# A change to a kernel

A Trainium2 kernel in raw Bass. Each change is traced through the code before it is run; then its result is given, and at the end why.

## The inputs

From the reference program:

~~~python
D_MODEL = 1024
BATCH = 1
SEQ = 256
DEPTH = 1
DEC_BATCH = 8
DEC_SEQ = 1
PAST_LEN = 1024
PAGE_SIZE = 128
HEAD_DIM = 64
D_ATTN = D_MODEL // 2
N_HEADS = D_ATTN // HEAD_DIM
N_KV_HEADS = N_HEADS // 4
GROUP = N_HEADS // N_KV_HEADS
WINDOW = 128
ATTN_BLOCK = 128
ROT_DIM = HEAD_DIM // 4
ROPE_THETA = 500000.0
D_RNN = D_MODEL - D_ATTN
N_RNN_BLOCKS = 8
RNN_BLOCK_W = D_RNN // N_RNN_BLOCKS
CONV_WIDTH = 4
LRU_C = 8.0
D_MIX = D_ATTN + D_RNN
KV_W = N_KV_HEADS * HEAD_DIM
D_IN = D_ATTN + 2 * KV_W + 2 * D_RNN
N_EXPERTS = 32
TOP_K = 4
D_FF_EXPERT = D_MODEL
SWIGLU_LIMIT = 7.0
SWIGLU_ALPHA = 1.702
MOE_BLOCK = 128
EPS = 1e-6
kernel_name = "hymba_swa_sink_rglru_moe_step"
~~~

The reference program's inputs, by name, type and shape:

~~~text
x_prompt: float32 [1, 256, 1024]
x_sample: float32 [8, 1, 1024]
cache_k: float32 [1, 8, 128, 2, 64]
cache_v: float32 [1, 8, 128, 2, 64]
state_conv: float32 [1, 8, 3, 512]
state_h: float32 [1, 8, 512]
g_mix_norm: float32 [1, 1024]
w_in: float32 [1, 1024, 1792]
g_q_norm: float32 [1, 64]
g_k_norm: float32 [1, 64]
attn_sinks: float32 [1, 8]
conv_w: float32 [1, 4, 512]
conv_b: float32 [1, 512]
w_lru_a: float32 [1, 8, 64, 64]
b_lru_a: float32 [1, 8, 64]
w_lru_x: float32 [1, 8, 64, 64]
b_lru_x: float32 [1, 8, 64]
lru_lambda: float32 [1, 512]
g_attn_out: float32 [1, 512]
g_rnn_out: float32 [1, 512]
w_out: float32 [1, 1024, 1024]
g_ffn_norm: float32 [1, 1024]
w_router: float32 [1, 1024, 32]
b_router: float32 [1, 32]
w_gate_up: float32 [1, 32, 1024, 2048]
b_gate_up: float32 [1, 32, 2048]
w_down: float32 [1, 32, 1024, 1024]
b_down: float32 [1, 32, 1024]
~~~

## The kernel

This version passes the check below. Parts that the changes do not touch are left out, as marked.

~~~python
from contextlib import ExitStack
import concourse.bass as bass
from concourse import mybir
F32 = mybir.dt.float32
I32 = mybir.dt.int32
U32 = mybir.dt.uint32
ALU = mybir.AluOpType
ACT = mybir.ActivationFunctionType
AX = mybir.AxisListType.X
P = 128
D = 1024
KT = D // P
NP_ = 256
NS = 8
T = NP_ + NS
NT = 3
ROWS = (P, P, NS)
# ... lines 18 to 20 left out
NC = 4
# ... lines 22 to 32 left out
PIECE = 4 * FF
# ... lines 34 to 44 left out
CONST_GROUPS = [[("ident", 128)],
                [("ind10", 50), ("rot", 128), ("cos", T), ("sin", T), ("mask", 256)],
                [("diag", NS), ("mean", 1), ("valid", 1)],
                [("selb", 2 * 64), ("slot", CAP), ("iota", E), ("tok", NT)],
                [("tri", P), ("ones", P), ("same", P), ("trq", P)]]
# ... lines 50 to 52 left out
def hybrid_layer(nc, a, o):
    ctx = ExitStack()
    with ctx:
# ... lines 56 to 60 left out
        mem = sb("mem", [P, SLOTS * PIECE + EXTRA])
# ... lines 62 to 65 left out
        small = beyond(64, 64)
# ... lines 67 to 69 left out
        gm = beyond(212, KT)
        gateT = beyond(0, T)[0:E, :]
        x_row = beyond(264, NT * D).rearrange("p (i n) -> p i n", i=NT)
        xg = x_row[:, 2, :]
        xq = beyond(3336, D // 4)
# ... lines 75 to 80 left out
        def cc(name, p0=0, p1=P):
            return beyond(*coff[name])[p0:p1, :]
        ident = cc("ident")
        w_in = mem[:, 6 * PIECE:6 * PIECE + KT * D_IN].rearrange("p (k n) -> p k n", k=KT)
        hT_t = mem[:, SLOTS * PIECE - 2048:SLOTS * PIECE - 2048 + KT * T]
        hT = hT_t.rearrange("p (k t) -> p k t", k=KT)
        oT = hT_t[:, 1024:2080].rearrange("p (c t) -> p c t", c=NC)
# ... lines 88 to 90 left out
        yg = xc
# ... lines 92 to 95 left out
        wr = beyond(11564, KT * E).rearrange("p (k e) -> p k e", k=KT)
        brt = beyond(11820, E)
        qbd = beyond(11852, NS * 8).rearrange("p (b h) -> p b h", b=NS)
# ... lines 99 to 102 left out
        ps = ctx.enter_context(nc.psum_tensor("ps", [P, 8, 512], F32))
# ... lines 104 to 110 left out
        sq_f = late(PIECE, D // 2)
        xqT = late(PIECE + 512, 2 * P).rearrange("p (h m) -> p h m", h=2)
        k_rows = vT[:, 0:2 * P].rearrange("p (n d) -> p n d", n=2)
        WIDE = D + 3
        xn_row = beyond(3948, 2 * WIDE).rearrange("p (i n) -> p i n", i=2)
        xnq = beyond(3948 + 2 * WIDE, D // 4 + 3)
        idxg = beyond(6264, 3)
        gft = beyond(6268, KT)
# ... lines 119 to 125 left out
        xT_t = beyond(7900, KT * P)
        xT = xT_t.rearrange("p (k t) -> p k t", k=KT)
# ... lines 128 to 139 left out
        actT_first = xg[:, DG:D].rearrange("p (j t) -> p j t", j=4)
        OUTER_PAIR = [(odd, j) for odd in range(2) for j in range(GU)] + [(odd, GU + h) for odd in range(2) for h in range(2)]
        w_out = [slot[3 - half].rearrange("p (c n) -> p c n", c=NC) for half in range(2)]
# ... lines 143 to 150 stand in the diff
        sqq = scr[:, 0:5 * T].rearrange("p (c t) -> p c t", c=5)
        p1_sb = scr[:, 0:2048].rearrange("p (h k) -> p h k", h=8)
        p0_sb = scr[:, 2048:3072].rearrange("p (h k) -> p h k", h=8)
        sq_a = scr[:, 0:NC * T].rearrange("p (c t) -> p c t", c=NC)
        sq_as = scr[:, 1100:1100 + P]
        pT = scr[:, 3072:6144].rearrange("p (g n) -> p g n", g=6)
        kc = scr[:, 6144:7168].rearrange("p (b n) -> p b n", b=NS)
        vc = scr[:, 7168:8192].rearrange("p (b n) -> p b n", b=NS)
        kcT = kc
        s_sb = scr[0:64, 6144:6273]
        s_nT = scr[:, 6280:6344]
        s_pT = scr[:, 6344:6408]
        s_dT = scr[0:NS, 6408:6472]
        s_dg = scr[0:64, 6472:6480]
        st0 = scr[0:3, 6480:6992]
        st1 = x_row[0:NS, 2, 0:512]
        st2 = x_row[0:9, 2, 512:1024]
        rs_a, rs_r = smx[:, 0, 0:NT], smx[:, 1, 0:NT]
# ... lines 169 to 172 left out
        s_x = [sem(f"x_landed{i}") for i in range(NT)]
        s_win = [sem(f"win_landed{k}") for k in range(KT)]
        s_slot = [sem(f"slot_landed{j}") for j in range(SLOTS)]
        s_bgu = [sem(f"gu_bias_landed{j}") for j in range(2)]
# ... lines 177 to 183 stand in the diff
                 "sc_t", "sc_cp", "sc_tr", "s_rd", "s_neg", "s_exp", "s_pn", "s_ptr", "s_pcp", "s_pv",
                 "kr_tr", "krow_cp", "st_tr", "st_cp", "out_a", "xmid_a", "out_r", "xq_in", "xq", "xq_tr",
                 "xq_cp", "xmid", "wr_g", "xn1", "ss_f", "ms_f", "rstd_f",
                 "xnt_tr", "xnt_cp", "xnt_cp2", "logit", "topd", "tope", "mask", "posd", "ovd", "gt_tr", "gt_cp")
        S = {n: sem(n) for n in names}
# ... lines 189 to 199 left out
        w_dn = a["w_down"].rearrange("l e k n -> (l e k) n")
        bgu_v = a["b_gate_up"].rearrange("l e (h n c) -> n (l e h) c", h=2, n=2)
        GBANK = (0, 2, 3, 4, 5, 0, 2, 3)
# ... lines 203 to 208 stand in the diff
            def up(s, k=1):
                n[s.name] = n.get(s.name, 0) + k
                return n[s.name]
            return up
        @block.sync
        def _(sp):
            xp = a["x_prompt"].rearrange("b t d -> (b t) d")
            xsm = a["x_sample"].rearrange("b t d -> (b t) d")
            for i in range(2):
                sp.dma_start(x_row[:, i, :], xp[P * i:P * i + P, :]).then_inc(s_x[i], 16)
            sp.dma_start(x_row[0:NS, 2, :], xsm).then_inc(s_x[2], 16)
            sp.dma_start(ident, a["const"][:, 0:P]).then_inc(s_id, 16)
            sp.dma_start(v0, a["g_mix_norm"].rearrange("l (k p) -> (l k) p", p=P)).then_inc(s_id, 16)
# ... lines 222 to 225 left out
            for r0, n, src in ((R_CONV, 24, a["state_conv"][0].rearrange("b j c -> (b j) c")),
                               (R_H0, NS, a["state_h"][0]), (R_CW, 4, a["conv_w"][0]), (R_CB, 1, a["conv_b"]),
# ... lines 228 to 236 left out
            sp.dma_start(v2[2:2 + KT, :], a["g_ffn_norm"].rearrange("l (k p) -> (l k) p", p=P)).then_inc(s_vrow, 16)
            for k in range(4, KT):
# ... lines 239 to 242 left out
            def load_piece(s, e, j):
                if j < GU:
                    src = w_gu[bass.ds(e * D + j * 2 * P, 2 * P), :].rearrange("(p t) n -> p t n", t=2)
# ... lines 246 to 255 left out
            sp.dma_start(w_out[1], a["w_out"][0, DG:D, :].rearrange("(c p) n -> p c n", p=P)).then_inc(s_wout_r, 16)
            for i in range(2):
                load_first(i)
            sp.wait_ge(S["proj"], 14)
# ... lines 260 to 267 left out
            sp.wait_ge(S["out_a"], 5)
# ... lines 269 to 274 left out
                    sp.dma_start(b_gu[odd][n], bgu_v[n][2 * odd:2 * odd + 2, :]).then_inc(s_bgu[odd], 16)
            sp.dma_start(tokens, a["tokens"][:, :]).then_inc(s_tok, 16)
            sp.dma_start(gft.rearrange("p (k t) -> p k t", t=2),
                         a["g_ffn_norm"][0].rearrange("(k p t) -> p k t", p=P, t=2)).then_inc(s_gf, 16)
            sp.wait_ge(S["out_r"], 5)
            load_first(2)
            sp.wait_ge(S["logit"], NT)
            load_first(9)
            turn = ROUND * 2 * PIECES
            with sp.Fori(0, 2) as u:
                for n in range(turn):
# ... lines 286 to 317 left out
            for j in range(4):
                sp.dma_start(o["y_sample"][:, 0, 256 * j:256 * j + 256],
                             xq[32 * j:32 * j + NS, :]).then_inc(s_out, 16)
            for i in range(2):
                for h in range(2):
                    sp.wait_ge(m_add, ADDS * n_over + (done + 5 + 2 * i + h))
                    sp.sem_inc(sp_passed, 1)
                    sp.dma_start(yp[P * i:P * i + P, 512 * h:512 * h + 512],
                                 x_row[:, i, 512 * h:512 * h + 512]).then_inc(s_out, 16)
# ... lines 327 to 331 left out
        def _(pool):
            up = counter()
            def then(ins, name=None):
                s = S[name] if name else s_pool
                n = up(s)
                ins.then_inc(s, 1)
# ... lines 338 to 344 stand in the diff
                    pool.dma_start(bd[64 * j:64 * j + 64, n, :, 64 * j:64 * j + 64],
                                   w[0].rearrange("(c j) i o -> j i c o", j=2)[j]).then_inc(s_bd, 16)
            pool.wait_ge(s_win[3], 16)
# ... lines 348 to 352 left out
            for b in range(NS):
                pool.dma_start(sink_s[8 * b:8 * b + 8, :],
                               a["attn_sinks"].rearrange("l h -> h l")).then_inc(s_misc, 16)
            pool.wait_ge(s_zero, 4)
            for j in range(4):
                pool.dma_start(xq[32 * j:32 * j + NS, :],
# ... lines 359 to 365 left out
            def convolve(c):
                pool.wait_ge(S["proj_cp"], c + 1)
# ... lines 368 to 373 left out
            def per_channel(r):
                return vec[:, :, r:r + 1].to_broadcast([P, NC, NS])
            pool.wait_ge(s_misc, 16 * 11)
            pool.wait_ge(S["ht_cp"], 9)
            then(pool.tensor_tensor(wr[:, :, :], wr[:, :, :], vg[:, 2:2 + KT, None].to_broadcast([P, KT, E]), ALU.mult),
                 "wr_g")
# ... lines 380 to 388 left out
            pool.wait_ge(S["v_cp"], 1)
            pool.dma_start(o["new_v_prompt"][0, 0].rearrange("w k d -> w (k d)"), kv_new[:, 1, :]).then_inc(s_kout, 16)
            pool.dma_start(o["new_v_sample"][0, :, 127].rearrange("b k d -> b (k d)"),
                           kv_new[0:NS, 2, :]).then_inc(s_kout, 16)
# ... lines 393 to 397 left out
            pool.dma_start(o["new_k_sample"][0, :, 127].rearrange("b k d -> b (k d)"),
                           k_rows[0:NS, 1, :]).then_inc(s_kout, 16)
            def sum_squares(n, sq, sqs):
# ... lines 401 to 403 left out
                then(pool.tensor_copy(sqs.rearrange("p (j s) -> p j s", s=NS),
                                      sq[:, 0, None, NP_:T].to_broadcast([P, P // NS, NS])), "sum_o")
# ... lines 406 to 411 left out
            pool.memset(chosen, 0.0).then_inc(s_zero, 1)
        @block.scalar
        def _(act):
            up = counter()
            def then(ins, name=None):
                s = S[name] if name else s_act
                n = up(s)
                ins.then_inc(s, 1)
                act.wait_ge(s, n)
            def square_x(i):
                act.wait_ge(s_x[i], 16)
                then(act.activation(xn_dump[0:ROWS[i], :], x_row[0:ROWS[i], i, :], ACT.Square,
                                    accum_out=small[0:ROWS[i], i:i + 1]), "ss_x")
            def root_x(k):
                i = SEQ[k]
                act.wait_ge(S["ms_x"], k + 1)
                then(act.activation(small[0:ROWS[i], 8 + i:9 + i], small[0:ROWS[i], 4 + i:5 + i], ACT.Sqrt), "rstd_x")
            xn_dump = scr[:, 512:512 + D]
            act.wait_ge(s_zero, 1)
            then(act.activation(small[0:1, 63:64], xe[0:1, 0, 0:1], ACT.Sqrt))
            for i in SEQ:
# ... lines 433 to 440 stand in the diff
            act.wait_ge(S["proj"], 6)
            then(act.activation(vT[:, :], ps[:, 7, 0:T], ACT.Copy), "v_ev")
            act.wait_ge(S["ivqk"], 1)
            then(act.activation(st10, st10, ACT.Sqrt), "rsqk")
            act.wait_ge(S["lam_in"], 1)
            then(act.activation(small[:, 20:24], small[:, 16:20], ACT.Exp, scale=-1.0), "lamexp")
            def evacuate_x(c):
                act.wait_ge(S["proj"], c + 7)
                if c == 0:
                    act.wait_ge(s_zero, 1)
                src = ps[:, (c + 1) % 2, 0:T]
                then(act.activation(xs[:, c, :], src[:, NP_:T], ACT.Copy))
                then(act.activation(xe[:, c, 3:3 + NP_], src[:, 0:NP_], ACT.Copy), "proj_cp")
            def copy_kc(half):
                act.wait_ge(S["kc_tr"], half + 1)
                then(act.activation(kcT[:, 4 * half:4 * half + 4, :],
                                    ps[:, 0, :].rearrange("p (b n) -> p b n", b=4), ACT.Copy), "kc_cp")
            def exps(n, pt):
                act.wait_ge(S["neg_m"], n + 1)
                for h in range(8):
                    act.activation(pt[:, h, :], pt[:, h, :], ACT.Exp, scale=SCALE,
                                   bias=smx[:, 1, 8 * n + h:8 * n + h + 1],
                                   accum_out=smx[:, 2, 8 * n + h:8 * n + h + 1]).then_inc(s_act, 1)
# ... lines 464 to 467 left out
            act.wait_ge(S["v_tr"], 1)
            then(act.activation(kv_new[:, 0:2, :], ps[:, 7, 0:256].rearrange("p (b n) -> p b n", b=2), ACT.Copy))
            then(act.activation(kv_new[0:NS, 2, :], ps[0:NS, 7, 256:384], ACT.Copy), "v_cp")
# ... lines 471 to 477 left out
            then(act.activation(s_nT[:, :], ps[:, 6, 0:64], ACT.Copy), "sc_cp")
            evacuate_x(3)
            act.wait_ge(S["s_neg"], 1)
            then(act.activation(s_sb[:, :], s_sb[:, :], ACT.Exp, scale=SCALE, bias=small[0:64, 33:34],
                                accum_out=small[0:64, 34:35]))
            then(act.activation(small[0:64, 35:36], sink_s[:, :], ACT.Exp, bias=small[0:64, 33:34]), "s_exp")
            act.wait_ge(S["st_tr"], 1)
            then(act.activation(st0, ps[0:3, 2, :], ACT.Copy), "st_cp")
            act.wait_ge(S["st_tr"], 2)
            then(act.activation(st1, ps[0:NS, 3, :], ACT.Copy), "st_cp")
            act.wait_ge(S["kr_tr"], 1)
            then(act.activation(k_rows[:, 0, :], ps[:, 7, 0:128], ACT.Copy))
            then(act.activation(k_rows[0:NS, 1, :], ps[0:NS, 7, 128:256], ACT.Copy), "krow_cp")
            def copy_p(g):
                act.wait_ge(S["p_tr"], g + 1)
                then(act.activation(pT[:, g, :], ps[:, 2 + g, :], ACT.Copy), "p_cp")
            def gate(n):
                c, x = n // 2, n % 2
                act.wait_ge(S["gate"], n + 1)
                then(act.activation((uT if x else rT)[:, c, :], ps[:, GBANK[n], 0:T], ACT.Tanh, scale=0.5,
                                    bias=small[:, 56 + 4 * x + c:57 + 4 * x + c]), "gate_s")
# ... lines 499 to 501 left out
            then(act.activation(s_pT[:, :], ps[:, 1, 0:64], ACT.Copy))
            then(act.activation(s_dT[:, :], ps[0:NS, 1, 128:192], ACT.Copy), "s_pcp")
            copy_p(4)
            act.wait_ge(S["lam_in"], 2)
            def square_o(n):
                act.wait_ge(S["o_cp"], n + 1)
                then(act.activation(sq_a[:, :, P * n:P * n + P], ps[:, 6 + n, :].rearrange("p (c t) -> p c t", c=NC),
                                    ACT.Square), "sq_o")
# ... lines 510 to 516 left out
            act.wait_ge(S["o_cp"], 3)
            then(act.activation(sq_a[:, :, NP_:T], osum[:, :, :], ACT.Square), "sq_o")
# ... lines 519 to 524 left out
            for c in range(NC):
                act.wait_ge(S["u2"], c + 1)
                then(act.activation(tq[:, c, :], tq[:, c, :], ACT.Sqrt, scale=0.25), "us")
            act.wait_ge(S["y_cp"], 4)
            then(act.activation(yT[:, :, :], yT[:, :, :], ACT.Gelu_apprx_tanh), "gelu")
            act.wait_ge(S["iv_o"], 1)
# ... lines 531 to 540 stand in the diff
                                    accum_out=small[:, 36 + 8 * i + n:37 + 8 * i + n]), "ss_f")
            def root_f(k):
                i = RSEQ[k]
                act.wait_ge(S["ms_f"], k + 1)
                then(act.activation(small[:, 40 + i:41 + i], small[:, 40 + i:41 + i], ACT.Sqrt), "rstd_f")
            def copy_f(i, half):
                act.wait_ge(S["xnt_tr"], 2 * i + half + 1)
                then(act.activation(hT[:, 4 * half:4 * half + 4, P * i:P * i + P],
                                    ps[:, ((6, 7), (2, 3))[i][half], :].rearrange("p (k t) -> p k t", k=4), ACT.Copy),
                     "xnt_cp")
# ... lines 551 to 554 left out
            def scale_f(i):
                dst, src = (xnq[:, 0:D // 4], xq[:, :]) if i == 2 else (xn_row[:, i, 0:D], x_row[:, i, :])
                then(act.activation(dst, src, ACT.Copy, scale=small[:, 40 + i:41 + i]), "xn1")
            act.wait_ge(S["ms_o"], 2)
            square_f(0, 0)
            square_f(0, 1)
            copy_f(0, 0)
# ... lines 562 to 574 stand in the diff
            exp_top(1)
            exp_top(2)
            def copy_rows(g, half):
                act.wait_ge(m_xg, 2 * g + (half + 1))
                act.activation(xg[:, 512 * half:512 * half + 512].rearrange("p (b n) -> p b n", b=2), ps[:, 4 + 2 * half:6 + 2 * half, 0:256],
                               ACT.Copy).then_inc(m_xr, 1)
            def copy_x(g, half):
                act.wait_ge(m_xtr, 2 * g + (half + 1))
                for j in range(4):
                    kt = 4 * half + j
                    act.activation(xT[:, kt, :], ps[:, XBANK[half], P * j:P * j + P], ACT.Copy,
# ... lines 586 to 589 left out
            def copy_act(q, dst=actT):
                act.wait_ge(m_atr, q + 1)
                act.activation(dst[:, :, :], ps[:, 3, :].rearrange("p (j t) -> p j t", j=4),
                               ACT.Copy).then_inc(m_aT, 1)
# ... lines 594 to 623 left out
            act.activation(gateT, ps[0:E, 0, 0:T], ACT.Copy).then_inc(S["gt_cp"], 1)
# ... lines 625 to 634 left out
            act.activation(y_sb[1][64:128, :], ps[64:128, 3, :], ACT.Copy).then_inc(m_ysb, 1)
# ... lines 636 to 646 left out
        def _(dve):
            up = counter()
            def then(ins, name=None):
                s = S[name] if name else s_dve
                n = up(s)
                ins.then_inc(s, 1)
                dve.wait_ge(s, n)
            def inv(dst, src, scale):
                then(dve.tensor_scalar(dst, src, scale, EPS, ALU.mult, ALU.add))
            def mean_x(k):
                i = SEQ[k]
                dve.wait_ge(S["ss_x"], k + 1)
                r = slice(0, ROWS[i])
                inv(small[r, 4 + i:5 + i], small[r, i:i + 1], 1.0 / D)
                then(dve.reciprocal(small[r, 4 + i:5 + i], small[r, 4 + i:5 + i]), "ms_x")
            def diag(k):
                i = SEQ[k]
                dve.wait_ge(S["rstd_x"], k + 1)
                r = slice(0, ROWS[i])
                then(dve.tensor_scalar(diag_x[i][r, 0:ROWS[i]], ident[r, 0:ROWS[i]], small[r, 8 + i:9 + i], None,
                                       ALU.mult), "diag")
# ... lines 668 to 684 stand in the diff
            then(dve.tensor_copy(vecg[:, :], ps[:, 1, 0:NC * N_VROWS + 10]), "ht_cp")
            lam = vec[:, :, R_LAM]
            z, w, w2, acc = small[:, 20:24], small[:, 44:48], small[:, 48:52], small[:, 52:56]
# ... lines 688 to 694 left out
            for n in range(5):
                dve.wait_ge(S["sqqk"], n + 1)
                then(dve.tensor_scalar(qk[:, n, :], ps[:, 2 + n, 0:T], vg[:, n // 4:n // 4 + 1], None, ALU.mult), "qn")
            dve.wait_ge(s_con, 64)
            cosb = cc("cos")[:, None, :].to_broadcast([P, 5, T])
            sinb = cc("sin")[:, None, :].to_broadcast([P, 5, T])
            dve.wait_ge(S["msqk"], 1)
            then(dve.tensor_scalar(st10, ps[0:10, 0, 0:T], EPS, None, ALU.add))
            then(dve.reciprocal(st10, st10), "ivqk")
            then(dve.tensor_tensor(sqq[:, :, :], qk[:, :, :], cosb, ALU.mult))
            dve.wait_ge(S["rotd"], 1)
            then(dve.tensor_tensor(qk[:, :, :], ps[:, 2:7, 0:T], sinb, ALU.mult), "sin")
# ... lines 707 to 709 left out
            dve.wait_ge(s_zero, 3)
# ... lines 711 to 713 left out
            maskb = cc("mask")[:, None, :].to_broadcast([P, 8, 256])
# ... lines 715 to 752 left out
            then(dve.tensor_scalar(small[:, 28:32], acc, -LRU_C / 2, None, ALU.mult), "sp")
            dve.wait_ge(S["sc_tr"], 1)
            then(dve.tensor_tensor(s_dg[:, :], ps[0:64, 6, 64:72], cc("diag", 0, 64), ALU.mult))
# ... lines 756 to 762 left out
            def y_copy(c):
                dve.wait_ge(S["proj"], c + 11)
                then(dve.tensor_copy(yT[:, c, :], ps[:, (c + 1) % 2, 0:T]), "y_cp")
# ... lines 766 to 770 left out
            then(dve.tensor_scalar(s_dg[:, :], cc("diag", 0, 64), s_sb[:, 128:129], None, ALU.mult), "s_pn")
# ... lines 772 to 778 left out
            def out_copy(n):
                dve.wait_ge(S["pv"], n + 1)
                then(dve.tensor_tensor(oT[:, :, P * n:P * n + P], ps[:, 6 + n, :].rearrange("p (c t) -> p c t", c=NC),
                                       attn_gain(P), ALU.mult), "o_cp")
# ... lines 783 to 785 left out
            for g in range(2):
                r = slice(64 * g, 64 * g + 64)
# ... lines 788 to 791 left out
            then(dve.tensor_tensor(oT[:, :, NP_:T], osum[:, :, :], attn_gain(NS), ALU.mult), "o_cp")
            dve.wait_ge(S["gate_s"], 2 * NC)
# ... lines 794 to 801 left out
                then(dve.scalar_tensor_tensor(out=tq[:, c, :], in0=tq[:, c, :], scalar=1.0, in1=hs[:, c, :],
                                              op0=ALU.add, op1=ALU.mult), "u2")
            def add_a(i, n):
# ... lines 805 to 817 stand in the diff
                then(dve.tensor_tensor_scan(hs[:, c, 0:NP_], rT[:, c, 0:NP_], uT[:, c, 0:NP_], 0.0,
                                            ALU.mult, ALU.add))
            then(dve.tensor_tensor(hs[:, :, NP_:T], rT[:, :, NP_:T], vec[:, :, R_H0:R_H0 + NS], ALU.mult))
            then(dve.tensor_tensor(hs[:, :, NP_:T], hs[:, :, NP_:T], uT[:, :, NP_:T], ALU.add))
            dve.wait_ge(S["gelu"], 1)
            for c in range(NC):
                then(dve.scalar_tensor_tensor(out=yg[:, c, :], in0=yT[:, c, :], scalar=vec[:, c, R_GR:R_GR + 1],
# ... lines 825 to 827 left out
            inverse(rs_a, ps[:, 1, 0:NT], "iv_o")
# ... lines 829 to 832 left out
            dve.wait_ge(S["out_a"], 5)
            add_quarters(0, rs_a, "xq")
            dve.wait_ge(S["ms_o"], 2)
            inverse(rs_r, ps[:, 1, 8:8 + NT], "iv_o")
            def add_r(i, n, done):
                dve.wait_ge(S["rs_o"], 2)
                dve.wait_ge(S["out_r"], done)
                half = x_row[:, i, 512 * n:512 * n + 512]
                then(dve.scalar_tensor_tensor(out=half, in0=ps[:, (6, 2)[i] + n, :], scalar=rs_r[:, i:i + 1], in1=half,
                                              op0=ALU.mult, op1=ALU.add), "xmid")
            def mean_f(k):
                i = RSEQ[k]
                if i == 2:
                    dve.wait_ge(S["xq_tr"], 2)
                    sums = ps[:, 3, 16:17]
                else:
                    dve.wait_ge(S["ss_f"], 2 * i + 2)
                    sums = small[:, 36 + 8 * i:37 + 8 * i]
                    then(dve.tensor_tensor(sums, sums, small[:, 37 + 8 * i:38 + 8 * i], ALU.add))
                inv(small[:, 40 + i:41 + i], sums, 1.0 / D)
                then(dve.reciprocal(small[:, 40 + i:41 + i], small[:, 40 + i:41 + i]), "ms_f")
            def copy_f(i):
                dve.wait_ge(S["xnt_tr"], 2 * i + 2)
                then(dve.tensor_copy(hT[:, 4:8, P * i:P * i + P],
                                     ps[:, 7, :].rearrange("p (k t) -> p k t", k=4)), "xnt_cp2")
            def copy_q():
                dve.wait_ge(S["xq_tr"], 1)
                then(dve.tensor_copy(xqT, ps[:, 1, P:3 * P].rearrange("p (h m) -> p h m", h=2)), "xq_cp")
# ... lines 861 to 868 left out
            def top4(k):
                i = RSEQ[k]
                dve.wait_ge(S["logit"], k + 1)
# ... lines 872 to 879 left out
                then(dve.tensor_tensor(ohv[:, i], cc("iota")[:, None, :].to_broadcast([P, TK, E]),
                                       ixf[:, i, :, None].to_broadcast([P, TK, E]), ALU.is_equal))
                if i == 2:
                    then(dve.tensor_scalar(ohv[:, i], ohv[:, i], cc("valid"), None, ALU.mult))
# ... lines 884 to 889 left out
                then(dve.tensor_scalar(gt[:, i, :], ex[:, i, :], sm[:, i:i + 1], None, ALU.mult))
                then(dve.tensor_tensor(ohv[:, i], ohv[:, i], gt[:, i, :, None].to_broadcast([P, TK, E]), ALU.mult))
                then(dve.tensor_reduce(gate_cols[:, i, 0:E], ohv[:, i].rearrange("p k e -> p e k"), AX, ALU.add))
# ... lines 893 to 899 stand in the diff
                                  cc("slot")[:, None, :].to_broadcast([P, 2, CAP]),
                                  place_cols[:, i, 0:2, None].to_broadcast([P, 2, CAP]),
                                  ALU.is_equal).then_inc(m_oh, 1)
            def put_gates(pair_cols):
                dve.tensor_copy(xn_row[:, :, D + 1:WIDE], gate_cols[:, 0:2, pair_cols]).then_inc(m_oh, 1)
                dve.tensor_copy(xnq[:, D // 4 + 1:D // 4 + 3], gate_cols[:, 2, pair_cols]).then_inc(m_oh, 1)
# ... lines 906 to 908 left out
            copy_f(0)
            mean_f(0)
            add_r(1, 1, 4)
# ... lines 912 to 922 stand in the diff
            for k in range(NT):
                gates(k)
            then(dve.tensor_copy(xn_row[:, :, D], cc("tok")[:, 0:2]))
            then(dve.tensor_copy(xnq[:, D // 4:D // 4 + 1], cc("tok")[:, 2:3]))
            put_gates(slice(0, 2))
            slotb = cc("slot")[:, None, None, :].to_broadcast([P, NT, 2, CAP])
# ... lines 929 to 948 left out
            def over_half(h):
                r8 = slice(8 * h, 8 * h + 8)
                m_b = cc("iota")[:, r8, None].to_broadcast([P, 8, E])
                then(dve.tensor_tensor(m8, over_e(incl), m_b, ALU.is_le))
                then(dve.tensor_reduce(exps[:, r8], m8, AX, ALU.add))
                then(dve.tensor_tensor(sel8, over_e(cc("iota")), exps[:, r8, None].to_broadcast([P, 8, E]),
# ... lines 955 to 957 left out
                then(dve.tensor_tensor(nth[:, r8], nth[:, r8], cc("iota")[:, r8], ALU.subtract))
# ... lines 959 to 965 left out
            def over_list():
                ov = rt[0:1, 192:193 + N_OVER]
                twice = rt[0:1, 210:210 + N_OVER // 2]
                then(dve.tensor_scalar(twice, cc("iota", 0, 1)[:, 0:N_OVER // 2], 2.0, None, ALU.mult))
# ... lines 970 to 976 left out
            def place_gates(p):
                dve.wait_ge(m_idx, p + 1)
                for a_ in range(2):
                    r = slice(64 * a_, 64 * a_ + 64)
                    dve.tensor_scalar(gated[r, :], tokens[r, :], idxg[r, 0:1], idxg[r, 1 + a_:2 + a_], ALU.is_equal,
                                      ALU.mult).then_inc(m_gated, 1)
            def add(n):
                dve.wait_ge(m_pl, 3 * n + 1)
                for j in range(4):
                    r = slice(32 * j, 32 * j + NS)
                    dve.tensor_tensor(xq[r, :], xq[r, :], ps[r, 0, 0:256], ALU.add).then_inc(m_add, 1)
                for i in range(2):
                    dve.wait_ge(m_pl, 3 * n + (i + 2))
                    for h in range(2):
                        half = x_row[:, i, 512 * h:512 * h + 512]
                        dve.tensor_tensor(half, half, ps[:, PLACE[i][h], :], ALU.add).then_inc(m_add, 1)
            def activate(q, odd, bank=1):
                gu = ps[:, bank:bank + 2, :].rearrange("p n c -> p (n c)")
# ... lines 995 to 1008 left out
            def pair_first():
                choose(1)
                activate(0, 0)
                activate(1, 1, bank=4)
# ... lines 1013 to 1059 left out
            add(n_over + PAIRS - 1)
        @block.tensor
        def _(pe):
# ... lines 1063 to 1074 stand in the diff
                for c in range(NC):
                    transpose(ps[:, n % 2, c * N_VROWS:(c + 1) * N_VROWS], v1[:, P * c:P * c + P], N_VROWS)
                transpose(ps[:, n % 2, NC * N_VROWS:NC * N_VROWS + 10], v2, 10).then_inc(S["ht_tr"], 1)
            def product(n, bank, kt):
                if n >= 4:
                    return pe.matmul(ps[:, bank, 0:T], w_in[:, kt, P * n:P * n + P], hT[:, kt, :],
                                     start=(kt == 0), stop=(kt == KT - 1))
                for g in range(2):
                    mm = pe.matmul(ps[64 * g:64 * g + 64, bank, 0:T], w_in[:, kt, 256 * g + 64 * n:256 * g + 64 * n + 64],
                                   hT[:, kt, :], start=(kt == 0), stop=(kt == KT - 1))
                return mm
# ... lines 1086 to 1097 stand in the diff
                    if order[n] is None:
                        vectors(n)
                    else:
# ... lines 1101 to 1104 left out
                pe.wait_ge(S["ht_cp"], n)
                pe.wait_ge(s_win[kt], 16)
                for m in range(6):
                    mm = product(m, 2 + m, kt)
                    if kt == KT - 1:
                        mm.then_inc(S["proj"], 1)
            def project(n, bank):
                for kt in range(KT):
                    mm = product(n, bank, kt)
                mm.then_inc(S["proj"], 1)
            pe.wait_ge(s_con, 64)
            for c in range(5):
                pe.wait_ge(S["sqqk"], c + 1)
                mm = pe.matmul(ps[0:10, 0, 0:T], cc("ind10")[:, 10 * c:10 * c + 10], sqq[:, c, :],
                               start=(c == 0), stop=(c == 4))
            mm.then_inc(S["msqk"], 1)
            for c in range(5):
                pe.wait_ge(S["qn"], c + 1)
                mm = pe.matmul(ps[:, 2 + c, 0:T], cc("rot"), qk[:, c, :], start=True, stop=True)
            mm.then_inc(S["rotd"], 1)
            project(6, 1)
            pe.wait_ge(S["v_ev"], 1)
            for n in range(2):
                transpose(ps[:, 7, P * n:P * n + P], vT[:, P * n:P * n + P], P)
            transpose(ps[0:NS, 7, 256:384], vT[:, NP_:T], P).then_inc(S["v_tr"], 1)
            pe.wait_ge(S["rsqk"], 1)
            pe.wait_ge(S["sin"], 1)
# ... lines 1132 to 1136 left out
            def k_transposes(half):
                pe.wait_ge(s_kc, 16)
                for b in range(4):
                    mm = transpose(ps[:, 0, P * b:P * b + P], kc[:, 4 * half + b, :], P)
                mm.then_inc(S["kc_tr"], 1)
            k_transposes(0)
            pe.wait_ge(S["roped"], 1)
            pe.wait_ge(S["v_cp"], 1)
# ... lines 1145 to 1152 left out
            pe.wait_ge(S["kc_cp"], 1)
            project(7, 0)
            pe.wait_ge(S["proj_cp"], 1)
            project(8, 1)
            pe.wait_ge(S["proj_cp"], 2)
# ... lines 1158 to 1160 left out
            pe.wait_ge(S["kc_cp"], 2)
            pe.matmul(ps[0:64, 6, 64:64 + NS], qbd[:, :, :].rearrange("p b h -> p (b h)"), qk[:, 4, NP_:T],
                      start=True, stop=True)
            for b in range(NS):
# ... lines 1165 to 1170 left out
            transpose(ps[0:NS, 7, 128:256], qk[:, 4, NP_:T], P).then_inc(S["kr_tr"], 1)
            pe.wait_ge(S["proj_cp"], 3)
            project(10, 1)
            def states(bank, rows, src):
                for c in range(NC):
                    mm = transpose(ps[0:rows, bank, P * c:P * c + P], src(c), P)
                mm.then_inc(S["st_tr"], 1)
            pe.wait_ge(S["proj_cp"], 4)
# ... lines 1179 to 1181 left out
            states(3, NS, lambda c: xs[:, c, :])
            pe.wait_ge(S["y_cp"], 1)
            project(12, 1)
            pe.wait_ge(S["y_cp"], 2)
# ... lines 1186 to 1199 left out
            pe.wait_ge(S["y_cp"], 3)
            transpose(ps[:, 1, 0:64], s_sb[:, 0:128], 64)
            transpose(ps[0:NS, 1, 128:192], s_dg[:, :], 64).then_inc(S["s_ptr"], 1)
            def gate(n):
                pe.wait_ge(*((S["y_cp"], 4), (S["p_cp"], 1), (S["p_cp2"], 1), (S["p_cp"], 2), (S["p_cp2"], 2),
                             (S["gate_s"], 1), (S["gate_s"], 2), (S["gate_s"], 3))[n])
# ... lines 1206 to 1228 left out
            pe.matmul(ps[:, 1, 320:384], kv_new[0:NS, 2, :], s_dT, start=True, stop=True)
            for b in range(NS):
                r = slice(8 * b, 8 * b + 8)
# ... lines 1232 to 1235 left out
            def out_half(i, n, src, half, bank, name):
                for c in range(NC):
                    mm = pe.matmul(ps[:, bank, :], src[:, c, P * i:P * i + P],
                                   w_out[half][:, c, 512 * n:512 * n + 512], start=(c == 0), stop=(c == NC - 1))
                mm.then_inc(S[name], 1)
            def out_quarters(src, half, bank, name):
                for c in range(NC):
                    for j in range(4):
                        mm = pe.matmul(ps[32 * j:32 * j + NS, bank, 0:256], src[:, c, NP_:T],
                                       w_out[half][:, c, 256 * j:256 * j + 256],
                                       start=(c == 0), stop=(c == NC - 1))
                mm.then_inc(S[name], 1)
            def mean_squares(sq, sqs, col, name):
                for i in range(NT):
                    lhs = sqs if i == 2 else sq[:, 0, P * i:P * i + P]
# ... lines 1251 to 1272 stand in the diff
            def x_transposes_f(i, half, bank):
                for j in range(4):
                    kt = 4 * half + j
                    mm = transpose(ps[:, bank, P * j:P * j + P], x_row[:, i, P * kt:P * kt + P], P)
                mm.then_inc(S["xnt_tr"], 1)
            def logits(i):
                for kt in range(KT):
                    if i == 0 and kt % 4 == 0:
                        pe.wait_ge(S["xnt_cp2" if kt else "xnt_cp"], 1)
                    if i == 1 and kt % 4 == 0:
                        pe.wait_ge(S["xnt_cp"], 2 + kt // 4)
                    mm = pe.matmul(ps[:, LBANK[i], 0:E], hT[:, kt, P * i:P * i + P], wr[:, kt, :],
                                   start=(kt == 0), stop=(kt == KT - 1))
                mm.then_inc(S["logit"], 1)
            def logits_sample():
                pe.wait_ge(S["xq_cp"], 1)
                for kt in range(KT):
                    for g in range(4):
                        mm = pe.matmul(ps[32 * g:32 * g + 32, LBANK[2], 0:E], xqT[:, kt % 2, 32 * (kt // 2):32 * (kt // 2) + 32],
                                       wr[:, kt, :], start=(kt == 0), stop=(kt == KT - 1))
                mm.then_inc(S["logit"], 1)
            pe.wait_ge(S["xmid"], 2)
# ... lines 1295 to 1317 stand in the diff
                    if i != j:
                        lhs = cc("ones", 0, ROWS[j])
                    else:
                        lhs = cc("trq" if i == 2 else "tri", 0, ROWS[j])
# ... lines 1322 to 1325 left out
                    mm = pe.matmul(ps[:, LBANK[i], 0:E], lhs, msk[0:ROWS[j], j, :], start=(j == 0), stop=(i == j))
# ... lines 1327 to 1331 left out
                return pe.matmul(ps[:, QBANK[j], 0:n1 - n0], oneh[:, i, :], xn_row[:, i, n0:n1],
                                 start=(i == 0), stop=stop)
            def gather_sample(j, stop, wide=True):
# ... lines 1335 to 1340 stand in the diff
            pe.wait_ge(S["xn1"], 1)
            pe.wait_ge(m_oh, 1)
            for j in range(4):
# ... lines 1344 to 1355 left out
            for j in range(NT):
                mm = pe.matmul(ps[:, 3, 0:E], cc("ones", 0, ROWS[j]), msk[0:ROWS[j], j, :],
# ... lines 1358 to 1368 left out
            def x_transposes(g, half):
                pe.wait_ge(m_xr, 2 * g + (half + 1))
                pe.sem_inc(m_passed, 1)
                for j in range(4):
                    c = 512 * half + 2 * P * (j // 2) + j % 2
                    mm = transpose(ps[:, XBANK[half], P * j:P * j + P], xg[:, c:c + 2 * P - 1:2], P)
                mm.then_inc(m_xtr, 1)
            def slot_sums():
                for i in range(NT):
                    r = slice(0, ROWS[i])
                    pe.matmul(ps[:, 7, 256:259], oneh[r, i, :], (xnq[r, D // 4:] if i == 2 else xn_row[r, i, D:WIDE]), start=(i == 0), stop=(i == NT - 1))
            def first_gates():
                pe.wait_ge(m_oh, NT + 2)
                slot_sums()
                for i in range(NT):
                    mm = transpose(ps[0:E, 0, P * i:P * i + ROWS[i]], gate_cols[0:ROWS[i], i, 0:E], ROWS[i])
                mm.then_inc(S["gt_tr"], 1)
            selb = cc("selb").rearrange("p (h m) -> p h m", h=2)
# ... lines 1387 to 1396 left out
            def gate_up(p, r, odd, pieces, over=False, first=False, bank=1, at_half=None):
                for kt in range(KT):
# ... lines 1399 to 1406 left out
                    for n in range(2):
                        for h in range(2):
                            c = 2048 * (kt % 2) + 1024 * h + 512 * n
                            mm = pe.matmul(ps[64 * h:64 * h + 64, bank + n, :], xT[:, kt, 64 * odd:64 * odd + 64],
# ... lines 1411 to 1415 left out
                for n in range(2):
                    for h in range(2):
                        row = 64 * odd + 32 * n
                        mm = pe.matmul(ps[64 * h:64 * h + 64, bank + n, :], selb[row:row + 2, h, :], b_gu[odd][n],
# ... lines 1420 to 1439 left out
            def place_quarters(biases=False):
                terms = [(gated, y_sb)] + ([(gateT, down_biases)] if biases else [])
                for n, (lhs, rows) in enumerate(terms):
                    for j in range(4):
                        c = slice(256 * (j % 2), 256 * (j % 2) + 256)
                        mm = pe.matmul(ps[32 * j:32 * j + NS, 0, 0:256], lhs[:, NP_:T], rows[j // 2][:, c],
# ... lines 1446 to 1451 left out
            def pair(p, r, i, ahead, biases=False, over=False):
                pe.wait_ge(m_xT, p * KT + KT)
# ... lines 1454 to 1488 left out
            def down_last(odd, h, lhs, bank):
                w = landed(0, piece_last(odd, GU + h), False)
                for j in range(4):
                    if odd and h and j == 2:
                        pe.wait_ge(s_last, 16)
                    for n in range(2):
                        mm = pe.matmul(ps[64 * n:64 * n + 64, bank, :], lhs[:, j, 64 * h:64 * h + 64],
# ... lines 1496 to 1498 left out
            def pair_last():
                p = PAIRS - 1
                pe.wait_ge(m_xT, p * KT + KT)
# ... lines 1502 to 1623 left out
~~~

## The check

Each version is built for the chip and then run in the instruction-level simulator with its race detector on. The run must end, and the outputs must be finite and agree with the reference within bounds. A version can fail by a data race, a semaphore race, a deadlock, NaN or inf, wrong values, a read of memory that it has not written, or a refusal by the build. The simulator fills memory that was never written with NaN and refuses most reads of bytes that still belong to an earlier tile.

## Change 1, to the kernel above

~~~diff
--- before.py
+++ after.py
@@ -143,8 +143,6 @@
         scr = mem[:, 4 * PIECE:6 * PIECE]
         diag_x = [scr[:, P * i:P * i + P] for i in range(NT)]
         v0 = scr[0:KT, 384:512]
-        ones_t = scr[:, 2200:2328]
-        rb = scr[:, 2400:2400 + T]
         st10 = scr[0:10, 1400:1400 + T]
         v1 = scr[0:N_VROWS, 4096:4608]
         v2 = scr[0:10, 4608:4736]
@@ -177,7 +175,7 @@
         s_zero = sem("zeroed")
         s_last = sem("last_half_piece_landed")
         s_dve, s_act, s_pool = sem("dve_step"), sem("act_step"), sem("pool_step")
-        names = ("ss_x", "ms_x", "rstd_x", "diag", "rb_mm", "rb_cp", "sum_o", "ht_tr", "ht_cp", "proj", "proj_cp", "y_cp", "gelu", "kc_tr", "kc_cp", "v_ev", "v_tr", "v_cp", "sqqk", "msqk", "ivqk", "rsqk", "qn", "rotd", "sin",
+        names = ("gm_tr", "ss_x", "ms_x", "rstd_x", "diag", "sum_o", "ht_tr", "ht_cp", "proj", "proj_cp", "y_cp", "gelu", "kc_tr", "kc_cp", "v_ev", "v_tr", "v_cp", "sqqk", "msqk", "ivqk", "rsqk", "qn", "rotd", "sin",
                  "bcd", "roped", "conv", "lam_in", "lamexp", "sp", "gate", "gate_s", "av", "u2", "us", "rnn", "mixed",
                  "sq_o", "ms_o", "iv_o", "rs_o",
                  "scores", "masked", "neg_m", "exps", "pn", "p_tr", "p_cp", "p_cp2", "pv", "o_cp", "qbd_r",
@@ -203,6 +201,7 @@
         LBANK = (0, 2, 1)
         QBANK = (4, 5, 6, 7)
         XBANK = (4, 6)
+        ABANK = ((4, 5), (2, 3))
         block = ctx.enter_context(nc.Block())
         def counter():
             n = {}
@@ -338,7 +337,6 @@
                 pool.wait_ge(s, n)
             for t in (xe[:, :, 0:3], bd[:, :, :, :], qbd[:, :, :], xq[:, :]):
                 pool.memset(t, 0).then_inc(s_zero, 1)
-            pool.memset(ones_t, 1.0).then_inc(s_zero, 1)
             pool.wait_ge(s_zero, 2)
             for n, w in enumerate((a["w_lru_a"], a["w_lru_x"])):
                 for j in range(2):
@@ -433,8 +431,6 @@
                 square_x(i)
             for k in range(NT):
                 root_x(k)
-            act.wait_ge(S["rb_mm"], 1)
-            then(act.activation(rb, ps[:, 7, 0:T], ACT.Copy), "rb_cp")
             for n in range(5):
                 act.wait_ge(S["proj"], n + 1)
                 then(act.activation(sqq[:, n, :], ps[:, 2 + n, 0:T], ACT.Square), "sqqk")
@@ -531,10 +527,10 @@
             then(act.activation(rs_a, rs_a, ACT.Sqrt), "rs_o")
             act.wait_ge(S["rnn"], 1)
             then(act.activation(sq_r, yT[:, :, :], ACT.Square), "sq_o")
+            act.wait_ge(S["iv_o"], 2)
+            then(act.activation(rs_r, rs_r, ACT.Sqrt), "rs_o")
             act.wait_ge(S["st_tr"], 3)
             then(act.activation(st2, ps[0:9, 5, :], ACT.Copy), "st_cp")
-            act.wait_ge(S["iv_o"], 2)
-            then(act.activation(rs_r, rs_r, ACT.Sqrt), "rs_o")
             def square_f(i, n):
                 act.wait_ge(S["xmid"], 2 * i + n + 1)
                 then(act.activation(sq_f, x_row[:, i, 512 * n:512 * n + 512], ACT.Square,
@@ -562,13 +558,13 @@
             root_f(0)
             square_f(1, 0)
             scale_f(0)
+            copy_f(1, 0)
             square_f(1, 1)
+            copy_f(1, 1)
+            act.wait_ge(S["xq"], 2)
+            then(act.activation(sq_f[:, 0:D // 4], xq[:, :], ACT.Square, accum_out=small[:, 38:39]), "ss_f")
             root_f(1)
             scale_f(1)
-            copy_f(1, 0)
-            copy_f(1, 1)
-            act.wait_ge(S["xq"], 8)
-            then(act.activation(sq_f[:, 0:D // 4], xq[:, :], ACT.Square, accum_out=small[:, 38:39]), "ss_f")
             root_f(2)
             scale_f(2)
             exp_top(0)
@@ -668,17 +664,15 @@
             dve.wait_ge(s_id, 32)
             mean_x(0)
             mean_x(1)
+            dve.wait_ge(S["gm_tr"], 1)
+            then(dve.tensor_copy(gm[:, :], ps[:, 6, 0:KT]))
+            mean_x(2)
             diag(0)
             diag(1)
-            mean_x(2)
             diag(2)
-            dve.wait_ge(S["rb_mm"], 1)
-            then(dve.tensor_copy(gm[:, :], ps[:, 6, 0:KT]))
-            dve.wait_ge(S["rb_cp"], 1)
             def copy_h(kt):
                 dve.wait_ge(S["ht_tr"], kt + 1 + (kt > 4))
-                then(dve.scalar_tensor_tensor(out=hT[:, kt, :], in0=ps[:, (kt + (kt > 4)) % 2, 0:T], scalar=gm[:, kt:kt + 1],
-                                              in1=rb, op0=ALU.mult, op1=ALU.mult), "ht_cp")
+                then(dve.tensor_scalar(hT[:, kt, :], ps[:, (kt + (kt > 4)) % 2, 0:T], gm[:, kt:kt + 1], None, ALU.mult), "ht_cp")
             for kt in range(5):
                 copy_h(kt)
             dve.wait_ge(S["ht_tr"], 6)
@@ -805,13 +799,11 @@
                 dve.wait_ge(S["rs_o"], 1)
                 dve.wait_ge(S["out_a"], 2 * i + n + 1)
                 half = x_row[:, i, 512 * n:512 * n + 512]
-                then(dve.scalar_tensor_tensor(out=half, in0=ps[:, 2 + 2 * i + n, :], scalar=rs_a[:, i:i + 1], in1=half,
+                then(dve.scalar_tensor_tensor(out=half, in0=ps[:, ABANK[i][n], :], scalar=rs_a[:, i:i + 1], in1=half,
                                               op0=ALU.mult, op1=ALU.add), "xmid_a")
             def add_quarters(bank, rs, name):
-                for j in range(4):
-                    r = slice(32 * j, 32 * j + NS)
-                    then(dve.scalar_tensor_tensor(out=xq[r, :], in0=ps[r, bank, 0:256], scalar=rs[r, 2:3],
-                                                  in1=xq[r, :], op0=ALU.mult, op1=ALU.add), name)
+                then(dve.scalar_tensor_tensor(out=xq[:, :], in0=ps[:, bank, 0:256], scalar=rs[:, 2:3],
+                                              in1=xq[:, :], op0=ALU.mult, op1=ALU.add), name)
             for c in range(NC):
                 dve.wait_ge(S["us"], c + 1)
                 then(dve.tensor_tensor(uT[:, c, :], uT[:, c, :], tq[:, c, :], ALU.mult))
@@ -893,7 +885,7 @@
             def places(k):
                 i = RSEQ[k]
                 dve.wait_ge(S["posd"], k + 1)
-                dve.wait_ge(s_zero, 6)
+                dve.wait_ge(s_zero, 5)
                 then(dve.scalar_tensor_tensor(out=place_cols[:, i, 0:E], in0=ps[:, LBANK[i], 0:E],
                                               scalar=float(POS0), in1=msk[:, i, :], op0=ALU.add, op1=ALU.mult))
                 dve.tensor_tensor(oneh[:, i, :].rearrange("p (a s) -> p a s", a=2),
@@ -912,11 +904,12 @@
             dve.wait_ge(S["out_r"], 5)
             add_quarters(4, rs_r, "xq")
             mean_f(1)
+            copy_q()
             top4(0)
-            copy_q()
             top4(1)
+            dve.wait_ge(S["logit"], NT)
+            places(0)
             mean_f(2)
-            places(0)
             places(1)
             top4(2)
             places(2)
@@ -1063,12 +1056,13 @@
             def transpose(out, in_, k):
                 return pe.transpose(out, in_, ident[0:k, 0:k])
             pe.wait_ge(s_id, 32)
-            transpose(ps[:, 6, 0:KT], v0, KT)
+            transpose(ps[:, 6, 0:KT], v0, KT).then_inc(S["gm_tr"], 1)
+            pe.wait_ge(S["diag"], NT)
             def h_block(n, kt):
                 for i in range(NT):
                     r = slice(0, ROWS[i])
-                    pe.wait_ge(s_x[i], 16)
-                    mm = transpose(ps[:, n % 2, P * i:P * i + ROWS[i]], x_row[r, i, P * kt:P * kt + P], ROWS[i])
+                    mm = pe.matmul(ps[:, n % 2, P * i:P * i + ROWS[i]], x_row[r, i, P * kt:P * kt + P],
+                                   diag_x[i][r, 0:ROWS[i]], start=True, stop=True)
                 mm.then_inc(S["ht_tr"], 1)
             def vectors(n):
                 pe.wait_ge(s_vrow, 16 * 15)
@@ -1086,12 +1080,6 @@
             order = [0, 1, 2, 3, 4, None, 5, 6, 7]
             h_block(0, 0)
             h_block(1, 1)
-            pe.wait_ge(s_zero, 5)
-            pe.wait_ge(S["diag"], NT)
-            for i in range(NT):
-                r = slice(0, ROWS[i])
-                mm = pe.matmul(ps[:, 7, P * i:P * i + ROWS[i]], ones_t[r, :], diag_x[i][r, 0:ROWS[i]], start=True, stop=True)
-            mm.then_inc(S["rb_mm"], 1)
             for n in range(1, len(order) + 1):
                 if 2 <= n < len(order):
                     pe.wait_ge(S["ht_cp"], n - 1)
@@ -1251,22 +1239,24 @@
                     mm = pe.matmul(ps[:, 1, col + i:col + i + 1], lhs, cc("mean"), start=True, stop=True)
                 mm.then_inc(S[name], 1)
             pe.wait_ge(s_wout, 32)
+            pe.wait_ge(S["gate_s"], 5)
+            pe.wait_ge(S["o_cp"], 2)
+            out_half(0, 0, oT, 0, ABANK[0][0], "out_a")
+            out_half(0, 1, oT, 0, ABANK[0][1], "out_a")
             pe.wait_ge(S["gate_s"], 2 * NC)
-            pe.wait_ge(S["o_cp"], 3)
-            out_half(0, 0, oT, 0, 2, "out_a")
-            out_half(0, 1, oT, 0, 3, "out_a")
             pe.wait_ge(S["sum_o"], 1)
             mean_squares(sq_a, sq_as, 0, "ms_o")
-            out_half(1, 0, oT, 0, 4, "out_a")
-            out_half(1, 1, oT, 0, 5, "out_a")
+            out_half(1, 0, oT, 0, ABANK[1][0], "out_a")
+            out_half(1, 1, oT, 0, ABANK[1][1], "out_a")
+            pe.wait_ge(S["o_cp"], 3)
             out_quarters(oT, 0, 0, "out_a")
             pe.wait_ge(s_wout_r, 16)
             pe.wait_ge(S["mixed"], NC)
             out_half(0, 0, yg, 1, 6, "out_r")
+            out_half(0, 1, yg, 1, 7, "out_r")
             pe.wait_ge(S["sum_o"], 2)
             pe.wait_ge(S["iv_o"], 1)
             mean_squares(sq_r, sq_rs, 8, "ms_o")
-            out_half(0, 1, yg, 1, 7, "out_r")
             pe.wait_ge(S["xmid_a"], 4)
             states(5, 9, lambda c: hs[:, c, NP_ - 1:T])
             out_half(1, 0, yg, 1, 2, "out_r")
@@ -1295,23 +1285,23 @@
             x_transposes_f(0, 0, 6)
             x_transposes_f(0, 1, 7)
             out_half(1, 1, yg, 1, 3, "out_r")
-            out_quarters(yg, 1, 4, "out_r")
-            pe.wait_ge(S["wr_g"], 1)
-            pe.wait_ge(S["xq"], 4)
-            logits(0)
             pe.wait_ge(S["xmid"], 3)
             x_transposes_f(1, 0, 2)
+            pe.wait_ge(S["xq"], 1)
+            out_quarters(yg, 1, 4, "out_r")
             pe.wait_ge(S["xmid"], 4)
             x_transposes_f(1, 1, 3)
-            pe.wait_ge(S["xq"], 8)
+            pe.wait_ge(S["wr_g"], 1)
+            logits(0)
+            pe.wait_ge(S["xq"], 2)
             pe.wait_ge(S["iv_o"], 2)
             for h in range(2):
                 mm = transpose(ps[:, 1, P + P * h:2 * P + P * h], xq[:, P * h:P * h + P], P)
             mm.then_inc(S["xq_tr"], 1)
             logits(1)
-            pe.wait_ge(S["ss_f"], 5)
-            pe.matmul(ps[:, 3, 16:17], cc("same"), small[:, 38:39], start=True, stop=True).then_inc(S["xq_tr"], 1)
-            logits_sample()
+            def sample_sums():
+                pe.wait_ge(S["ss_f"], 5)
+                pe.matmul(ps[:, 3, 16:17], cc("same"), small[:, 38:39], start=True, stop=True).then_inc(S["xq_tr"], 1)
             msk = oht[:, 0:96].rearrange("p (i e) -> p i e", i=NT)
             def count_before(i):
                 for j in range(i + 1):
@@ -1335,6 +1325,8 @@
                 n0, n1 = quarter(j, wide)
                 r = slice(32 * j, 32 * j + 32)
                 return pe.matmul(ps[:, QBANK[j], 0:n1 - n0], oneh[r, 2, :], xnq[r, 0:n1 - n0], start=False, stop=stop)
+            logits_sample()
+            sample_sums()
             count_before(0)
             count_before(1)
             pe.wait_ge(S["st_cp"], 3)
~~~

### Trace

1. Hunks in order.
 - `ones_t`, `rb` go. In the names, `gm_tr` comes in and `rb_mm`, `rb_cp` go out.
 - `ABANK = ((4, 5), (2, 3))`. Pool loses the ones memset.
 - ACT loses the `rb` copy. Its `st2` copy moves behind the second `rs_o`. In the ffn part `copy_f(1, *)` and the `xq` square move up, and the wait becomes `xq` 2.
 - DVE copies `gm` after `gm_tr`, and `copy_h` becomes a `tensor_scalar`. `add_a` uses `ABANK`, `add_quarters` covers 128 rows, and the wait on `s_zero` becomes 5. `copy_q`, `places(0)` and `mean_f(2)` are reordered with a new wait on `logit`.
 - PE makes `h_block` by matmul with `diag_x`, and the ones matmuls go. The out_a/out_r order and waits change. `x_transposes_f(1, *)`, `out_quarters` and `logits(0)` are reordered. `logits_sample()` now precedes `sample_sums()`.

2. First norm. `matmul(out[128, ROWS], x_row[r, 128 cols], diag_x[r, ROWS])` gives x.T times the diagonal of rstd, in fp32 into PSUM, with K = 128, 128, 8. `copy_h` multiplies by `gm`. The product matches the old x·rb·gm. The three `start=True` writes per bank use disjoint columns and nothing accumulates, so the bit clears are harmless. The `s_x` waits are gone, but `diag` 3 follows `rstd_x`, `ms_x`, `ss_x`, and each `square_x` waits `s_x[i]`.

3. Does ACT overwrite `diag_x` (scr 0:384) with `sqq` (scr 0:1320) while PE still reads it? The old guard `rb_mm` is gone. `sqq[:, n]` waits `proj` n+1, whose increment is on the kt=7 product, issued after every h_block. The Trainium skill's tensor engine page says matmuls complete in program order, so the reads are over.

4. `gm` is read from bank 6 after `gm_tr`. Bank 6 is next written by `product(4, 6, 0)`, behind a wait on `ht_cp`, which DVE raises after the `gm` copy. DVE reaches `gm_tr` with only `s_id` needed on PE, so there is no cycle.

5. `s_zero`: four memsets in the loop and `chosen` make 5. `places` waits 5; the waits of 1, 2, 3, 4 name earlier memsets, and PE's wait on 5 is removed.

6. Banks of the attention half. `gate_s` 5 covers GBANK entries 0, 2, 3, 4, 5, so banks 4 and 5 are free for `out_half(0, *)`. `o_cp` 2 covers oT columns 0:256. `gate_s` 8 frees 2, 3 and 0. The wait on `o_cp` 3 now comes after `mean_squares` into bank 1. The sum behind `sum_o` 1 reads `sq[:, 0, NP_:T]`, which ACT writes only after `o_cp` 3; Pool's own wait is left out. Out_a increments stay 1, 2, 3, 4, 5, matching `add_a`. Banks 6 and 7 for out_r are past `square_o` the same way. `xmid_a` 4 precedes use of 5, 2, 3 and 4.

7. `add_quarters` now reads all 128 rows. Are rows 8..31 of each quadrant written? Bank 0 had gate 5 over 128 rows and columns 0:264; bank 4 had `out_half(0, 0)` over 128 rows. `rs[:, 2:3]` has 128 values because `sqs` repeats eight samples 16 times. `xq` was wholly zeroed. The spare rows become finite stray values. `valid` zeroes their one-hot entries, each row's logits come from its own column, and only `NS` rows are stored. That suspicion closes on `ohv ... cc("valid")`.

8. Counts of `xq` are now 1 and 2. PE waits 1 before the quarters into bank 4, 2 before transposing; ACT waits 2. `xnt_cp` runs 1 (0,0), 2 (1,0), 3 (1,1), and `logits(1)` waits 2 then 3, so bank 2 is free before its logits, and bank 3 before `sample_sums`.

9. Deadlock test. DVE `add_r(1, 1, 4)` needs out_r 4, already issued. `add_quarters` needs out_r 5, for which PE needs only `xq` 1 and `xmid` 3. `mean_f(1)` needs `ss_f` 4, for which ACT needs `xnt_tr` 3 ahead of `square_f(1, 1)`. `places(0)` needs posd 1, behind `sample_sums` and `ss_f` 5, which ACT gives before `root_f(2)`. `mean_f(2)` then finds `xq_tr` 2. The ACT move of `st2` needs `iv_o` 2, which depends on `ms_o` 2, ahead of the states. No cycle shows.

10. What did `logit` = 3 promise before, and what now? Before, PE did `wait_ge(S["ss_f"], 5)`, then `logits_sample()`. So `logit` 3 implied that ACT's `activation(sq_f[:, 0:D // 4], xq, Square)` had finished. Now `logits_sample()` waits only `xq_cp` 1, and the `ss_f` wait follows it.

11. Who uses `logit` 3? Sync: `sp.wait_ge(S["logit"], NT)` then `load_first(9)`. D_IN = 512 + 256 + 1024 = 1792, so `w_in` is 14336 columns, 6·PIECE to 9.5·PIECE at PIECE 4096. `hT_t` starts at SLOTS·PIECE − 2048, which is 9.5·PIECE if SLOTS is 10, so hT would lie in slot 9. `sq_f = late(PIECE, 512)` sits directly below `xqT = late(PIECE + 512, 256)`. `late` is left out. That the load waits for the last reader of both `hT` and `xqT` fits a base where late(PIECE) is the start of slot 9.

12. Does another chain order the ACT square before that load? `logit` 3 includes `xnt_cp` 3, given by `copy_f(1, 1)`, just before the square on ACT. It includes `xq_cp` 1, which comes from DVE after `mean_f(1)` with `ss_f` 4. Neither includes `ss_f` 5. ACT's square starts at `xq` 2 and has no edge to sync. The DMA's writes of slot 9 and the write of `sq_f[:, 0:256]` are then unordered. Values would survive only by timing.

13. DVE's other orders: `places(0)` waits `logit` 3 and posd 1, and the later bank 3 count needs the mask of `top4(2)`, after `mean_f(2)`. These hold.

14. Weighing: the norms, banks, counts and wait cycles hold on the printed lines. The weak place is the swap of `logits_sample()` and `sample_sums()`, which removes the `ss_f` 5 edge from `logit` 3 while sync loads slot 9. The placement of `sq_f` in that slot is inferred, so some doubt stays. The forecast is a data race between the DMA of `load_first(9)` and the scratch write of ACT.

Verdict before the run: it fails with a data race (chance of passing: 42 in 100).

### Result

The version failed with a data race.

~~~text
RaceCondition: Single-core race (core 0)
WRITE(mem) without proper synchronization with prior op WRITE(mem) which is Activation instruction #95, but this WRITE is only synchronized with Activation instructions through #94. The current op is SDMA packets on HWDGE queue of SP (qSPDynamicHW) engines 0,1,2,3,4,5,6,7,8,9,10,11,12,13,14,15 (#50 on engine 0).
Prior Instruction I-1393 : ACT Activation wait:S[xq]>=2 out=[dt.float32@mem_set+36864:[[53182, 128], [1, 256]], dt.float32@mem_set+41062:[[53182, 128], [1, 1]]] in=[dt.float32@mem_set+44296:[[53182, 128], [1, 256]], 0, 1, 0] func=ActivationFunctionType.Square  update:S[ss_f]++1
Current Instruction I-112 :  SP DMACopy wait:S[logit]>=3 out=[dt.float32@mem_set+36864:[[53182, 128], [1, 4096]]] in=[dt.float32@in_w_down_dram_set+524288:[[4096, 128], [1, 4096]]] queue=qSPDynamicHW mode=Copy oob_is_err=True cce_op=AluOpType.bypass single_packet=False ant_dge_precooked=True  update:S[slot_landed9]+=16
~~~

## Trying a fix

Steps 10 to 12 found this. The prior write is ACT I-1393, the `xq` square into `mem` from 36864 (slot 9); the current one is SP's I-112, released by `logit` 3. The load needs `ss_f` 5; a wait on SP leaves PE's new order intact.

~~~diff
--- before.py
+++ after.py
@@ -279,4 +279,5 @@
             load_first(2)
             sp.wait_ge(S["logit"], NT)
+            sp.wait_ge(S["ss_f"], 5)
             load_first(9)
             turn = ROUND * 2 * PIECES
~~~

ACT raises `ss_f` four times in `square_f` and a fifth time on the `xq` square, so 5 covers the last write of `sq_f`, while `logit` 3 still covers the readers of `hT` and `xqT`. The square needs `xq` 2 and nothing from slot 9, so no cycle appears. The remaining risk is a second fault hidden by the first, in the new bank order or behind left-out lines. Chance of passing: 82 in 100.

The patched version passed the check.

The pass confirms that ordering `load_first(9)` after `ss_f` 5 ends the fault; the patched version was not run on a chip. The patch cures it and keeps PE's new order. It holds that load, and what SP issues after it, until ACT's square is done. By the printed code, moving `sample_sums()` back ahead of `logits_sample()` would restore the same order, at the cost of that part of the change; it was not run. No hunk was tested alone.

## Why change 1 failed

The deciding rule comes from the message: a DMA's write must be synchronized with an engine's prior write to the same bytes. Before the change, PE ran `pe.wait_ge(S["ss_f"], 5)` and the `same` matmul ahead of `logits_sample()`, so `logit` 3 carried that order to SP. The Trainium skill's architecture page calls unsynced concurrent access to the same memory a real hazard.

On a chip, a late dump could replace `w_down` weights; whether the timing ever allows it is not run.

The trace in hindsight. The forecast of a data race was right. Step 10 decided it, by asking what `logit` 3 used to promise; steps 11 and 12 followed it to the pair in the message. Step 11 rested on the left-out `late` and an assumed SLOTS of 10. The message supports both: offset 36864 is 9·4096, and `xq` at 44296 is 3336 past 40960, which is 10·4096. Step 12's claim that the chain stops at the copy just before the square fits "through #94". The patched version passed, so no second fault showed behind the norm, bank, count and deadlock checks of steps 2 to 9. The chance of 42 was cautious because the placement of `sq_f` was inferred.

To carry over. When a wait on one engine is moved past an instruction whose semaphore another engine or a DMA queue relies on, list every waiter on that semaphore and check which memory accesses were ordered before each waiter only through the moved wait.
